# A change to a kernel

A Trainium2 kernel in raw Bass. Each change is traced through the code before it is run; then its result is given, and at the end why.

## The inputs

From the reference program:

~~~python
D_MODEL = 2048
BATCH = 1
SEQ = 256
DEPTH = 1
DEC_BATCH = 8
DEC_SEQ = 8
PAST_LEN = 2048
PAGE_SIZE = 128
N_HEADS = 16
HEAD_DIM = 64
N_KV = 4
GROUP = N_HEADS // N_KV
CMP_LEN = 32
CMP_STRIDE = 16
SEL_BLOCK = 64
SEL_TOP = 16
WINDOW = 512
Q_CHUNK = 64
WIN_QBLK = 128
SSM_WIDTH = D_MODEL // 2
SSM_GROUP = 16
SSM_NGROUPS = SSM_WIDTH // SSM_GROUP
SSM_STATE = 64
D_FF = ((-(-8 * D_MODEL // 3)) + 255) // 256 * 256
Q_COLS = N_HEADS * HEAD_DIM
KV_COLS = N_KV * HEAD_DIM
IN_COLS = Q_COLS + 6 * KV_COLS + 3 * N_HEADS + SSM_WIDTH + 2 * D_MODEL
EPS = 1e-6
NEG = -1e30
FORCE_SCORE = 1e4
kernel_name = 'nsa_s5_gated_hybrid_step'
~~~

The reference program's inputs, by name, type and shape:

~~~text
x_prompt: float32 [1, 256, 2048]
x_sample: float32 [8, 8, 2048]
cache_kv: float32 [1, 160, 128, 4, 4, 64]
state_win: float32 [1, 8, 512, 2, 4, 64]
state_ssm_re: float32 [1, 8, 64, 64]
state_ssm_im: float32 [1, 8, 64, 64]
page_table: int32 [8, 16]
g_mix: float32 [1, 2048]
w_in: float32 [1, 2048, 7728]
w_cmp_pe: float32 [1, 2, 32, 64]
w_cmp_pool: float32 [1, 2, 32]
w_cmp_phi: float32 [1, 2, 64, 64]
w_attn_out: float32 [1, 1024, 2048]
ssm_lam_re: float32 [1, 64, 64]
ssm_lam_im: float32 [1, 64, 64]
ssm_log_dt: float32 [1, 64]
ssm_b_re: float32 [1, 64, 64, 16]
ssm_b_im: float32 [1, 64, 64, 16]
ssm_c_re: float32 [1, 64, 16, 64]
ssm_c_im: float32 [1, 64, 16, 64]
ssm_d: float32 [1, 1024]
w_glu: float32 [1, 1024, 4096]
w_out: float32 [1, 2048, 2048]
g_ffn: float32 [1, 2048]
w_gate: float32 [1, 2048, 5632]
w_up: float32 [1, 2048, 5632]
w_down: float32 [1, 5632, 2048]
g_final: float32 [2048]
~~~

## The kernel

This version passes the check below. Parts that the changes do not touch are left out, as marked.

~~~python
from contextlib import ExitStack, contextmanager
import numpy as np
import concourse.bass as bass
from concourse import mybir
F32 = mybir.dt.float32
F32R = mybir.dt.float32r
I32 = mybir.dt.int32
ALU = mybir.AluOpType
ACT = mybir.ActivationFunctionType
AX_X = mybir.AxisListType.X
P = 128
DM = 2048
SEQ = 256
NB, NQ = 8, 8
NT = SEQ + NB * NQ
KT = DM // P
NH, HD, NKV, GRP = 16, 64, 4, 4
PAST, PAGE = 2048, 128
NPG = PAST // PAGE
WIN = 512
# ... lines 21 to 27 left out
GH = NG // 2
# ... lines 29 to 31 left out
NC_P = 15
# ... lines 33 to 39 left out
def slope(h):
    return float(2.0 ** (-8.0 * (h + 1) / NH))
# ... lines 42 to 51 left out
    bias, valid = [], []
    for qt in range(2):
# ... lines 54 to 65 left out
    for br in range(3):
# ... lines 67 to 75 left out
    at, cols = {}, 0
    for name, a in parts.items():
        at[name] = (cols, cols + a.shape[1])
# ... lines 79 to 90 left out
_, CAT = small_constants()
CW = max(b for _, b in CAT.values())
def build(nc, ins, outs):
# ... lines 94 to 98 left out
    with ExitStack() as ctx:
        def sb(name, shape, dt=F32):
            return ctx.enter_context(nc.sbuf_tensor(name, shape, dt))
        sems, blocks, used = {}, [0], []
        lasting = ("raw_landed", "hi_ready", "split_ready", "tile_full", "bank_free", "stored", "y_stored", "x_spilled", "half_early", "sg_out", "early_")
        def S(name):
            if name not in sems:
                sems[name] = nc.alloc_semaphore(name if name.startswith(lasting) else f"{name}_{blocks[0]}")
            return sems[name]
# ... lines 108 to 114 left out
        PS = [ctx.enter_context(nc.psum_tensor(f"bank{i}", [P, 512], F32)) for i in range(8)]
# ... lines 116 to 119 left out
        oT = sb("oT", [P, 8, NT])
        ysT = sb("ysT", [P, 8, NT])
        gcol = sb("gcol", [P, 48])
        gN = sb("gN", [P, 2, 48])
# ... lines 124 to 129 left out
        rstd = sb("rstd", [P, NT])
# ... lines 131 to 136 left out
        place = {}
# ... lines 138 to 145 left out
            place["arena"] = stack.enter_context(nc.sbuf_tensor(name, [P, size], F32))
        def C(name, rows=P):
            a, b = CAT[name]
            return cst[0:rows, a:b]
        def scratch(region=None, size=None):
            if region is None:
                region, size = place["arena"][:, :], place["size"]
            at = [0]
            def take(width):
                a = at[0]
                at[0] += width
                assert at[0] <= size, at[0]
                return region[:, a:a + width]
            return take
        ident = C("ident")
# ... lines 161 to 269 left out
        kvT = kept.enter_context(nc.sbuf_tensor("kvT", [P, 12, NT], F32))
        qT = kept.enter_context(nc.sbuf_tensor("qT", [P, 8, NT], F32))
        uT = oT
        UTa_flat = ysT[:, :, :].rearrange("p k n -> p (k n)")
        with ExitStack() as alias:
            alias.enter_context(nc.sbuf_tensor("w1_place", [P, 6 * KT * P], F32))
            raw3 = [alias.enter_context(nc.sbuf_tensor(f"half_raw{r}", [P, 8 * P], F32)) for r in range(3)]
            state_par = alias.enter_context(nc.sbuf_tensor("state_par", [P, 2560], F32))
        with ExitStack() as alias:
            alias.enter_context(nc.sbuf_tensor("unit_place", [P, 3840], F32))
# ... lines 280 to 286 left out
        take = scratch()
# ... lines 288 to 296 left out
        TOK = [P, P, NT - 2 * P]
# ... lines 298 to 322 left out
        with program() as block:
# ... lines 324 to 377 left out
            def _(pe):
# ... lines 379 to 383 left out
                def turn_x(k):
# ... lines 385 to 387 left out
                    for t in range(3):
                        tr = nc.tensor.transpose(PS[4 + k % 4][:, t * P:(t + 1) * P], xrow[:, t, k * P:(k + 1) * P], ident)
# ... lines 390 to 417 left out
                for t in range(2):
                    tr = nc.tensor.transpose(PS[4][:, t * 48:(t + 1) * 48], gT[0:48, t * P:(t + 1) * P], ident[0:48, 0:48])
# ... lines 420 to 429 left out
                for a in range(3):
                    tr = nc.tensor.transpose(PS[2][:, a * GH:(a + 1) * GH], lamn[0:GH, a, :], ident[0:GH, 0:GH])
# ... lines 432 to 578 left out
        halves_w.enter_context(nc.sbuf_tensor("halves_place", [P, 4 * 8 * P], F32R))
        mid = halves_w.enter_context(nc.sbuf_tensor("mid", [P, 8192], F32))
        halves_w.enter_context(nc.sbuf_tensor("half_raw_place", [P, 3 * 8 * P], F32))
# ... lines 582 to 600 left out
            def D():
                n = at[0]
                if n == gates.n:
                    return
                at[0] += 1
                pe.wait_ge(S("w_split"), n + 1)
                t, h = n // 2, n % 2
                if h == 0 and t == 1 and gates.t0:
                    pe.wait_ge(S("last_gate_read"), 1)
                if h == 0 and t >= 2:
                    pe.wait_ge(S("gate_read"), t - 1)
                for k in range(8):
                    for m, (w, x) in enumerate(((half_hi, 0), (half_hi, 1), (half_lo, 0))):
                        mm = pe.matmul(PS[t % 2][:, 0:NT], w[h][:, k * P:(k + 1) * P], actr[:, x, 8 * h + k, :],
                                       start=h == 0 and k == 0 and m == 0, stop=h == 1 and k == 7 and m == 2)
                mm.then_inc(S("w_used"), 1)
# ... lines 617 to 623 left out
            def D():
                n = at[0]
                if n == gates.n:
                    return
                at[0] += 1
                if 1 <= n < gates.n - 2:
                    half_load(act, gates, n + 2)
                if done <= n + 1 < gates.n:
                    half_round(act, gates, n + 1)
                if n % 2 == 0 and n >= 2:
                    gate_store(act, gates, n // 2 - 1)
# ... lines 635 to 644 left out
            def D():
                n = at[0]
                if n == gates.n:
                    return
                at[0] += 1
                if n % 2 == 0 and n >= 2:
                    gate_out(dve, gates, n // 2 - 1)
                if done <= n + 1 < gates.n:
                    half_rest(dve, n + 1)
# ... lines 654 to 656 left out
        inner.enter_context(nc.sbuf_tensor("state_par_place", [P, 2560], F32))
# ... lines 658 to 661 left out
        take = scratch()
# ... lines 663 to 687 left out
        EB = [take_ys(256).rearrange("p (r s c) -> p r s c", r=2, s=L) for _ in range(4)]
# ... lines 689 to 701 left out
        with program() as block:
# ... lines 703 to 748 left out
            def _(pe):
                D = dense_pe(pe, gates)
                D()
                for r in range(2):
                    for t in range(8):
                        tr = nc.tensor.transpose(PS[4 + 2 * r + t // 4][:, (t % 4) * P:(t % 4 + 1) * P],
                                                 Cn[:, r, t, :, :].rearrange("p d s -> p (d s)"), ident)
                tr.then_inc(S("ct_full"), 1)
                for r in range(2):
                    for t in range(2):
                        tr = nc.tensor.transpose(PS[3][:, (2 * r + t) * P:(2 * r + t + 1) * P], h0n[:, r, t, :], ident)
# ... lines 760 to 763 left out
                def turn_pair(m):
# ... lines 765 to 768 left out
                    for r in range(2):
                        tr = nc.tensor.transpose(bank[:, r * P:(r + 1) * P], EB[m % 4][:, r].rearrange("p s c -> p (s c)"), ident)
# ... lines 771 to 917 left out
                def link(ins):
                    order[0] += 1
                    ins.then_inc(S("s5_order"), 1)
                    dve.wait_ge(S("s5_order"), order[0])
# ... lines 922 to 1075 left out
        take = scratch(mid[:, :], 8192)
        kvp = take(3 * 1536).rearrange("p (t n) -> p t n", t=3)
        Sb = [take(4 * SEQ).rearrange("p (h k) -> p h k", h=4) for _ in range(2)]
        Pc = take(512).rearrange("p (h c) -> p h c", h=NH)
# ... lines 1080 to 1088 stand in the diff
        Gr = take(2 * P).rearrange("p (g n c) -> p g n c", g=2, n=4)
        kcT = take(32).rearrange("p (g c) -> p g c", g=2)
        Vbd = take(4 * 256).rearrange("p (g n d) -> p g n d", g=4, n=4)
# ... lines 1092 to 1098 stand in the diff
        QP, RQ = 4, 4
        NQUAD = NPG // QP
        EARLY = 2 * QP
        x_flat, ys_flat = (buf[:, :, :].rearrange("p k n -> p (k n)") for buf in (xT, ysT))
# ... lines 1103 to 1109 stand in the diff
        u_v = [kvp[:, 0, 768 + 512 * br:1024 + 512 * br] for br in range(2)]
        n_pool = cache_kv.shape[1]
        page_rows = cache_kv[0].rearrange("n t a g d -> n t (a g d)")
        def load_page(sp, dst, n, landed):
            b, q, j = n // NPG, n // QP % NQUAD, n % QP
            n = b * NPG + j * NQUAD + q
# ... lines 1116 to 1122 left out
        with program() as block:
# ... lines 1124 to 1174 left out
            def _(act):
                act.wait_ge(S("last_gate_read"), 1)
                act.dma_start(sg_dram[:, MG_S5 - 1, :], sgb[1]).then_inc(S("sg_out1"), 16)
                for n, (t, c) in enumerate(kv_turns):
                    if n % 2:
                        act.wait_ge(S("turn_full"), n + 1)
                        nc.scalar.copy(kvp[0:TOK[t], t, c * 512:(c + 1) * 512], PS[4 + n % 4][0:TOK[t], :]).then_inc(S("turned_act"), 1)
# ... lines 1182 to 1188 left out
                nc.scalar.activation(Gp[:, :, 0:NC_P], pl[:, :, 0:NC_P], ACT.Gelu_apprx_tanh).then_inc(S("pgelu_ready"), 1)
                D()
                for qt in range(2):
                    act.wait_ge(S("pc_shifted"), qt + 1)
                    nc.scalar.activation(Sc, Sc, ACT.Exp).then_inc(S("pc_exp"), 1)
                    D()
                    if qt == 0:
                        D()
# ... lines 1197 to 1213 stand in the diff
                        if m == 0:
# ... lines 1215 to 1221 stand in the diff
            @block.tensor
            def _(pe):
                for n, (t, c) in enumerate(kv_turns):
                    if n >= 4:
                        pe.wait_ge(S(("turned_dve", "turned_act")[n % 2]), n // 2 - 1)
                    for j in range(4):
                        tr = nc.tensor.transpose(PS[4 + n % 4][0:TOK[t], j * P:(j + 1) * P], kvT[:, 4 * c + j, t * P:t * P + TOK[t]], ident)
                    tr.then_inc(S("turn_full"), 1)
# ... lines 1230 to 1247 left out
                for qt in range(2):
                    for g, n in ((2 * c + i, n) for c in range(2) for n in range(4) for i in range(2)):
                        h, a = 4 * g + n, (g % 2) * 64
                        mm = pe.matmul(PS[(6, 2)[g % 2]][:, h * 32:h * 32 + NC_P], qT[a:a + 64, (g // 2) * 4 + n, qt * P:(qt + 1) * P],
                                       kcT[a:a + 64, g // 2, 0:NC_P], start=True, stop=True)
                    mm.then_inc(S("pcs_full"), 1)
                    D()
                    if qt == 0:
                        D()
                    pe.wait_ge(S("pc_ready"), qt + 1)
                    for g in range(4):
# ... lines 1259 to 1317 stand in the diff
                dve.wait_ge(S("sg_out1"), 16 * ((MG_S5 - 1) // 2))
                V.tensor_tensor(sgb[1], PS[1][:, 0:NT], rstd[:, :], ALU.mult).then_inc(S("last_gate_read"), 1)
                order = [0]
                def link(ins):
                    order[0] += 1
                    ins.then_inc(S("p_order"), 1)
                    dve.wait_ge(S("p_order"), order[0])
                for n, (t, c) in enumerate(kv_turns):
                    if n % 2 == 0:
                        dve.wait_ge(S("turn_full"), n + 1)
                        V.tensor_copy(kvp[0:TOK[t], t, c * 512:(c + 1) * 512], PS[4 + n % 4][0:TOK[t], :]).then_inc(S("turned_dve"), 1)
# ... lines 1329 to 1333 left out
                for v in range(2):
                    V.tensor_scalar(pl[:, 2 * v:2 * v + 2, 0:NC_P], parts[:, 2 * v:2 * v + 2, 0, 0:NC_P], pec[:, v:v + 1], None, ALU.add).then_inc(S("p_order"), 1)
# ... lines 1336 to 1348 left out
                for qt in range(2):
                    dve.wait_ge(S("pcs_full"), qt + 1)
                    bias = C("biascp")[:, qt * 240:(qt + 1) * 240].rearrange("p (h c) -> p h c", h=NH)
                    valid = C("validcp")[:, qt * NC_P:(qt + 1) * NC_P].unsqueeze(1).broadcast_to([P, NH, NC_P])
                    for par in range(2):
                        for g in (par, par + 2):
                            hs = slice(4 * g, 4 * g + 4)
                            ins = V.tensor_tensor(Sc[:, hs, :], PS[(6, 2)[par]][:, :].rearrange("p (h c) -> p h c", h=NH)[:, hs, 0:NC_P],
                                                  bias[:, hs, :], ALU.add)
                    link(ins)
                    link(V.tensor_reduce(cm, Sc, AX_X, ALU.max))
                    V.tensor_tensor(Sc, Sc, cm.unsqueeze(2).broadcast_to([P, NH, NC_P]), ALU.subtract).then_inc(S("pc_shifted"), 1)
                    D()
                    if qt == 0:
# ... lines 1363 to 1414 stand in the diff
                used.clear()
# ... lines 1416 to 1419 left out
        take = scratch()
        take_ys = scratch(ys_flat, 8 * NT)
        spare = (CAT["distp"][0], CAT["validcp"][1])
# ... lines 1423 to 1429 stand in the diff
            quad[q] = take(QP * 1024).rearrange("p (j n) -> p j n", j=QP)
# ... lines 1431 to 1455 left out
        Pcs = take_c(NC_S)
# ... lines 1457 to 1466 stand in the diff
            aF = alias.enter_context(nc.sbuf_tensor("actF", [P, 2 * KT * NT], F32))
# ... lines 1468 to 1473 left out
        take = scratch()
# ... lines 1475 to 1492 left out
        outputs = [(y_prompt[0, 0:P], P), (y_prompt[0, P:SEQ], P), (y_sample.rearrange("b t d -> (b t) d"), TOK[2])]
        LAST = FC - 1
        SUM = [PS[7], PS[2], PS[3]]
        def page_wait(eng, n):
            loads = n // RP + (n % RP >= EARLY)
            if loads:
                eng.wait_ge(S(f"page_landed{n % RP // 2}"), 32 * loads)
# ... lines 1500 to 1506 stand in the diff
            n = NQUAD * t + q
            return ((0, 1) if n == 0 else (n + 1,)) if t < 2 and n + 1 < NU else ()
# ... lines 1509 to 1518 stand in the diff
                    for u in range(turns_of[key[0]]):
                        TURN[key[0], key[1], turns_of[key[0]] * key[2] + u] = len(TURN)
            u = [tuple(("u", n, 0) for n in scored_before(t, q)) for q in range(NQUAD)]
            for key in (*u[0], ("keys", f, 0), *u[1], ("keys", f, 1), ("window", m, 0), ("new", m, 0), *u[2], ("keys", f, 2),
                        *u[3], ("keys", f, 3)):
                if key[1] is not None:
                    SCORE[key] = len(SCORE)
        with program() as block:
# ... lines 1527 to 1630 left out
            def _(pe):
                def turn_bank(*key):
                    n = TURN[key]
                    if n >= 2:
                        pe.wait_ge(S("turn_copied"), n - 1)
                    return PS[6 + n % 2]
# ... lines 1637 to 1641 left out
                def turn_and_pool(b, q):
                    for pair in range(2):
                        bank = turn_bank("keys", b, 2 * q + pair)
                        for j in range(2):
                            n = (b * NQUAD + q) * QP + 2 * pair + j
                            page_wait(pe, n)
                            for g in range(2):
                                tr = nc.tensor.transpose(bank[:, (2 * j + g) * P:(2 * j + g + 1) * P],
# ... lines 1650 to 1664 left out
                def turn_pooled(b):
                    bank = turn_bank("pooled", b, 0)
                    pe.wait_ge(S("pooled_kept"), b + 1)
                    for a in range(4):
                        tr = nc.tensor.transpose(bank[:, a * P:(a + 1) * P], pq[:, a * P:(a + 1) * P], ident)
                    tr.then_inc(S("turned"), 1)
                def unit_scores(n):
                    br, g = units[n]
                    a = (g % 2) * 64
                    bank = score_bank("u", n, 0)
                    for h in range(4):
                        mm = pe.matmul(bank[:, h * P:(h + 1) * P], u_q[a:a + 64, (g // 2) * 4 + h, :], u_k[br][a:a + 64, g // 2, :],
                                       start=True, stop=True)
# ... lines 1678 to 1703 stand in the diff
                    for n in scored_before(t, q):
                        unit_scores(n)
                def behind(t, q):
                    if turned_before(t, q) is not None:
                        unit_out(turned_before(t, q))
                    if (t, q) == (2, 0):
                        unit_out(NU - 1)
                def scores(b, q):
                    bank = score_bank("keys", b, q)
                    pe.wait_ge(S("turn_copied"), TURN["keys", b, 2 * q + 1] + 1)
# ... lines 1714 to 1716 left out
                def turn_p(k, n):
                    bank = turn_bank("p", k, n)
                    pe.wait_ge(S("p_ready"), 2 * k + (1 if n < 4 else 2))
                    if n < 5:
                        for j in range(4):
                            src = Ss[k % 3][:, (4 * n + j) * P:(4 * n + j + 1) * P] if n < 4 else Sws[k % 2][:, j * P:(j + 1) * P]
                            tr = nc.tensor.transpose(bank[:, j * P:(j + 1) * P], src, ident)
                    else:
                        nc.tensor.transpose(bank[0:NQ, 0:P], Ss[k % 3][:, PAST:PAST + NQ], ident)
                        tr = nc.tensor.transpose(bank[0:NQ, P:2 * P], Sws[k % 2][:, WIN:WIN + NQ], ident)
                    tr.then_inc(S("turned"), 1)
                def times_v(m, k):
                    pe.wait_ge(S("turn_copied"), TURN["p", m, k] + 1)
                    if k == 4 and m >= 2:
                        pe.wait_ge(S(f"wv_landed{m % 2}"), 48 * (m // 2))
                    if k == 0:
                        pe.wait_ge(S("v_kept"), NQUAD * (m + 1))
# ... lines 1734 to 1740 stand in the diff
                            for g in range(NKV):
# ... lines 1742 to 1750 left out
                def turn_od(k):
                    pe.wait_ge(S("od_ready"), k + 1)
                    nc.tensor.transpose(PS[5][:, P:2 * P], ods[k % 2].rearrange("p u d -> p (u d)"), ident).then_inc(S("odT_full"), 1)
                def compress(m):
                    pe.wait_ge(S("turn_copied"), TURN["pooled", m, 0] + 1)
# ... lines 1756 to 1767 left out
                def turn_recent(m):
# ... lines 1769 to 1772 left out
                    for pair in range(2):
                        bank = turn_bank("window", m, pair)
                        for j in range(2):
                            for g in range(2):
                                tr = nc.tensor.transpose(bank[:, (2 * j + g) * P:(2 * j + g + 1) * P],
# ... lines 1778 to 1804 left out
                def turn_y(n):
# ... lines 1806 to 1809 left out
                    for j in range(4):
                        tr = nc.tensor.transpose(bank[:, j * P:j * P + TOK[t]], yn[0:TOK[t], t, (4 * c + j) * P:(4 * c + j + 1) * P],
                                                 ident[0:TOK[t], 0:TOK[t]])
                    tr.then_inc(S("turned"), 1)
                for t in range(NB):
# ... lines 1815 to 1844 left out
                    turn_and_pool(f, 2)
# ... lines 1846 to 1854 stand in the diff
                    if with_y:
# ... lines 1856 to 1951 left out
                def turn_rows(n):
# ... lines 1953 to 1955 left out
                    for t in range(3):
                        for j in range(4):
                            tr = nc.tensor.transpose(PS[4 + t][0:TOK[t], j * P:(j + 1) * P], xr[:, 4 * n + j, t * P:t * P + TOK[t]], ident)
# ... lines 1959 to 1972 left out
            def _(act):
                def turned(*key):
                    n = TURN[key]
                    act.wait_ge(S("turned"), n + 1)
                    return PS[6 + n % 2]
# ... lines 1978 to 1984 left out
                def copy_p(k, n):
# ... lines 1986 to 1988 left out
                    else:
                        act.wait_ge(S("u_full"), NU)
                    if n < 5:
                        nc.scalar.copy(PT2[n % 2], bank[:, :]).then_inc(S("turn_copied"), 1)
                    else:
                        nc.scalar.copy(PT2[n % 2][0:NQ, 0:256], bank[0:NQ, 0:256]).then_inc(S("turn_copied"), 1)
                A = nc.scalar
                def unit_exp(n):
                    act.wait_ge(S("u_max"), n + 1)
                    for h in range(4):
                        ins = A.activation(u_s[n % 2][:, h, :], u_s[n % 2][:, h, :], ACT.Exp, bias=u_max[:, n, h:h + 1], accum_out=u_sum[:, n, h:h + 1])
                    ins.then_inc(S("u_exp"), 1)
                def copy_unit(n):
                    bank = turned("u", n, 0)
# ... lines 2003 to 2011 stand in the diff
                def exp_behind(t, q):
                    for n in scored_before(t, q):
                        unit_exp(n)
                def gelu(m):
                    bank = turned("pooled", m, 0)
# ... lines 2017 to 2021 left out
                    ins.then_inc(S("turn_copied"), 1)
# ... lines 2023 to 2060 left out
                for t in range(NB):
# ... lines 2062 to 2085 left out
                    if k is not None:
                        copy_p(k, 2)
# ... lines 2088 to 2096 stand in the diff
                        gelu_y(0)
                        gelu_y(1)
# ... lines 2099 to 2118 left out
                def gate_sigmoid(c):
                    act.wait_ge(S(f"sgb_back{c}"), 16)
                    A.activation(gb[c % 3], gb[c % 3], ACT.Sigmoid).then_inc(S("sgb_ready"), 1)
                def during_glu(i, s):
# ... lines 2123 to 2127 left out
                        act.wait_ge(S("m_ready"), t - 1)
# ... lines 2129 to 2135 stand in the diff
                        branch_sigmoid(t - 13)
                def round_m(t):
                    act.wait_ge(S("m_ready"), KT + t + 1)
                    A.copy(actr[:, 0, t, :], xT[:, t, :]).then_inc(S("m_rounded"), 1)
                def branch_sigmoid(c):
                    act.wait_ge(S(f"sga_back{c}"), 16)
                    A.activation(ga[:, 4 * c:4 * c + 4, :], ga[:, 4 * c:4 * c + 4, :], ACT.Sigmoid).then_inc(S("sga_ready"), 1)
# ... lines 2143 to 2246 left out
            def _(dve):
                V = nc.vector
                order = [0]
                def link(ins):
                    order[0] += 1
                    ins.then_inc(S("s_order"), 1)
                    dve.wait_ge(S("s_order"), order[0])
# ... lines 2254 to 2257 left out
                def keep_pooled(b):
                    dve.wait_ge(S("pool_full"), NQUAD * (b + 1))
                    if b:
                        dve.wait_ge(S("turned"), TURN["pooled", b - 1, 0] + 1)
                    V.tensor_copy(pq, PS[b % 2][:, :]).then_inc(S("pooled_kept"), 1)
                def unit_bias(n):
                    br, g = units[n]
                    bank = scored("u", n, 0)
                    s = u_s[n % 2]
                    if n >= 2:
                        dve.wait_ge(S("turned"), TURN["u", n - 2, 0] + 1)
                    for h in range(4):
                        ins = V.scalar_tensor_tensor(out=s[:, h, :], in0=dist0, scalar=-slope(4 * g + h), in1=bank[:, h * P:(h + 1) * P],
                                                     op0=ALU.mult, op1=ALU.add)
# ... lines 2272 to 2293 stand in the diff
                        dve.wait_ge(S("early_bias"), 16)
                    if q == 0 and b >= 3:
                        dve.wait_ge(S("turned"), TURN["p", b - 3, 5] + 1)
                    if q == 0 and b == 2:
                        dve.wait_ge(S("u_full"), NU)
                    V.tensor_tensor(Ss[b % 3][:, q * 512:(q + 1) * 512], bank[:, :], kbs[:, q * 512:(q + 1) * 512], ALU.add).then_inc(S("score_read"), 1)
                def compressed_max(m):
                    dve.wait_ge(S("cs_full"), m + 1)
                    link(V.tensor_tensor(Pcs, PS[4][:, 0:NC_S], C("biascs"), ALU.add))
                    V.tensor_reduce(mx3[:, 0:1], Pcs, AX_X, ALU.max, negate=True).then_inc(S("cmax_ready"), 1)
# ... lines 2304 to 2349 left out
                def combine(k):
                    rs3, od = rs3s[k % 2], ods[k % 2]
                    dve.wait_ge(S("p_ready"), 2 * k + 2)
# ... lines 2353 to 2364 left out
                for t in range(NB):
                    f, m, k = (b if 0 <= b < NB else None for b in (t, t - 1, t - 2))
# ... lines 2367 to 2374 stand in the diff
                        compressed_scale(m)
# ... lines 2376 to 2382 left out
                    bias_ahead(t, 3)
# ... lines 2384 to 2391 stand in the diff
                    if m is not None and not with_y:
                        maxima(m)
                    keep_scores(f, 3)
                    if with_y:
                        rest_y(2)
                        rest_y(3)
                        dve.wait_ge(S("v_kept"), NQUAD * NB)
# ... lines 2399 to 2537 left out
    arrays, ins, outs = {}, [], []
# ... lines 2539 to 2544 left out
        ins.append(ap[0] if name in _MATRICES else ap)
# ... lines 2546 to 2550 left out
~~~

## The check

Each version is built for the chip and then run in the instruction-level simulator with its race detector on. The run must end, and the outputs must be finite and agree with the reference within bounds. A version can fail by a data race, a semaphore race, a deadlock, NaN or inf, wrong values, a read of memory that it has not written, or a refusal by the build. The simulator fills memory that was never written with NaN and refuses most reads of bytes that still belong to an earlier tile.

## Change 1, to the kernel above

~~~diff
--- before.py
+++ after.py
@@ -1080,9 +1080,6 @@
         PcT = take(512)
         take = scratch()
         PTs = [take(4 * SEQ).rearrange("p (b h q) -> p b h q", b=2, h=4) for _ in range(2)]
-        top2b = place["size"]
-        oacc = [place["arena"][:, top2b - 1024 * (t + 1):top2b - 1024 * t].rearrange("p (h d) -> p h d", h=NH) for t in range(2)]
-        ot = [take(256).rearrange("p (h d) -> p h d", h=4) for _ in range(2)]
         nmx, rs, wgt = (take(64).rearrange("p (n h) -> p n h", h=4) for _ in range(3))
         pl = take(2 * 2 * 16).rearrange("p (a c) -> p a c", a=4)
         Gp = take(4 * 32).rearrange("p (a c) -> p a c", a=4)
@@ -1092,7 +1089,7 @@
         cm, cs_, cw = (take(NH) for _ in range(3))
         Sc = take(NH * NC_P).rearrange("p (h c) -> p h c", h=NH)
         take(2048)
-        work = [(1, br, c, s) for br in range(2) for c in range(2) for s in range(2)]
+        work = [(br, c, s) for c in range(2) for s in range(2) for br in range(2)]
         NW = len(work)
         kv_turns = [(t, c) for t in range(3) for c in (0, 1, 2)]
         gates = gates_p
@@ -1103,7 +1100,7 @@
         qst = [ys_flat[:, b * 128:(b + 1) * 128].rearrange("p (g r) -> p g r", g=2) for b in range(NB)]
         wns = [x_flat[:, v * 2048:(v + 1) * 2048].rearrange("p (t n) -> p t n", t=4) for v in range(2)]
         vnews = [x_flat[:, 4096 + v * 512:4096 + (v + 1) * 512].rearrange("p (a n) -> p a n", a=2) for v in range(2)]
-        units = [(br, g) for br in range(2) for g in range(NKV)]
+        units = [(br, g) for g in range(NKV) for br in range(2)]
         NU = len(units)
         u_q = unit_in[:, 0:1024].rearrange("p (h q) -> p h q", h=8)
         u_k = [unit_in[:, 1280 + 512 * br:1536 + 512 * br].rearrange("p (c k) -> p c k", c=2) for br in range(2)]
@@ -1197,17 +1194,15 @@
                     act.wait_ge(S("pct_full"), qt + 1)
                     nc.scalar.copy(PcT, PS[7][:, :]).then_inc(S("pct_copied"), 1)
                     D()
-                D()
                 for n in range(NW + 1):
                     if n < NW:
-                        KE = P * (work[n][0] + 1)
+                        D()
                         for h in range(4):
                             if h % 2 == 0:
                                 act.wait_ge(S("pmax_ready"), 2 * n + h // 2 + 1)
-                            ins = nc.scalar.activation(Sb[n % 2][:, h, 0:KE], Sb[n % 2][:, h, 0:KE], ACT.Exp,
+                            ins = nc.scalar.activation(Sb[n % 2][:, h, :], Sb[n % 2][:, h, :], ACT.Exp,
                                                        bias=nmx[:, n, h:h + 1], accum_out=rs[:, n, h:h + 1])
-                        ins.then_inc(S("p_ready"), 1)
-                        D()
+                        ins.then_inc(S("p_exp"), 1)
                     if n >= 1:
                         m = n - 1
                         act.wait_ge(S("pt_full"), m + 1)
@@ -1215,7 +1210,7 @@
                             act.wait_ge(S("stored"), 6 * 16)
                         if m >= 2:
                             act.wait_ge(S("o_full"), m - 1)
-                        for kb in range(work[m][0] + 1):
+                        for kb in range(2):
                             ins = nc.scalar.copy(PTs[m % 2][:, kb].rearrange("p h q -> p (h q)"), PS[4 + kb][:, :])
                         ins.then_inc(S("pt_copied"), 1)
                 end_act(act, gates)
@@ -1259,59 +1254,59 @@
                         tr = nc.tensor.transpose(PS[7][:, g * P:(g + 1) * P], Pc[:, 4 * g:4 * g + 4, :].rearrange("p h c -> p (h c)"), ident)
                     tr.then_inc(S("pct_full"), 1)
                     D()
-                    pe.wait_ge(S("pct_copied"), qt + 1)
-                    if qt:
-                        pe.wait_ge(S("pco_done"), qt)
-                    for g in range(4):
-                        mm = pe.matmul(PS[4 + g // 2][:, (g % 2) * 256:(g % 2 + 1) * 256], PcT[:, g * P:(g + 1) * P],
-                                       Vbd[:, g].rearrange("p n d -> p (n d)"), start=True, stop=True)
-                    mm.then_inc(S("pco_full"), 1)
-                D()
-                pe.wait_ge(S("pco_done"), 2)
+                    if qt == 0:
+                        pe.wait_ge(S("pct_copied"), 1)
+                        for k in range(8):
+                            mm = pe.matmul(PS[4 + k // 4][:, (k % 4) * P:(k % 4 + 1) * P], Vbd[:, k // 2, 2 * (k % 2):2 * (k % 2) + 2, :].rearrange("p n d -> p (n d)"),
+                                           PcT[:, (k // 2) * P:(k // 2 + 1) * P], start=True, stop=True)
+                        mm.then_inc(S("pco_full"), 1)
+                def compressed_part(c, s, bank):
+                    for i in range(2):
+                        g = 2 * c + i
+                        pe.matmul(bank[:, i * P:(i + 1) * P], Vbd[:, g, 2 * s:2 * s + 2, :].rearrange("p n d -> p (n d)"), PcT[:, g * P:(g + 1) * P],
+                                  start=i == 0, stop=False)
+                def unit_values(m):
+                    br, c, s = work[m]
+                    bank = PS[6 + m // 2 % 2]
+                    if br == 0:
+                        if m >= 4:
+                            pe.wait_ge(S("o_kept"), m // 2 - 1)
+                        compressed_part(c, s, bank)
+                    pe.wait_ge(S("pt_copied"), m + 1)
+                    for kb in range(2):
+                        for i in range(2):
+                            at = 768 + 512 * br + (2 * c + i) * 64
+                            for e in range(2):
+                                mm = pe.matmul(bank[64 * e:64 * (e + 1), i * P:(i + 1) * P], kvp[:, kb, at:at + 64], PTs[m % 2][:, kb, 2 * i + e, :],
+                                               start=False, stop=br == 1 and kb == 1 and i == 1)
+                    mm.then_inc(S("o_full"), 1)
+                pe.wait_ge(S("pct_copied"), 2)
+                pe.wait_ge(S("pco_done"), 1)
                 for n in range(NW + 2):
                     if n < NW:
-                        qt, br, c, s = work[n]
-                        KE = P * (qt + 1)
+                        br, c, s = work[n]
                         if n:
                             pe.wait_ge(S("s_read"), 2 * n)
                         for j in range(2):
                             for pair in range(2):
                                 a = pair * 64
-                                mm = pe.matmul(PS[2 + pair][:, j * 256:j * 256 + KE],
-                                               qT[a:a + 64, 4 * c + 2 * s + j, qt * P:(qt + 1) * P],
-                                               kvT[a:a + 64, 4 + 4 * br + c, 0:KE], start=True, stop=True)
+                                mm = pe.matmul(PS[2 + pair][:, j * 256:(j + 1) * 256],
+                                               qT[a:a + 64, 4 * c + 2 * s + j, P:2 * P],
+                                               kvT[a:a + 64, 4 + 4 * br + c, 0:SEQ], start=True, stop=True)
                                 if j:
                                     mm.then_inc(S("s_full"), 1)
                         D()
                     if 1 <= n <= NW:
                         m = n - 1
-                        qt = work[m][0]
                         pe.wait_ge(S("p_ready"), m + 1)
                         if m:
                             pe.wait_ge(S("pt_copied"), m)
-                        for kb in range(qt + 1):
+                        for kb in range(2):
                             for h in range(4):
                                 tr = nc.tensor.transpose(PS[4 + kb][:, h * P:(h + 1) * P], Sb[m % 2][:, h, kb * P:(kb + 1) * P], ident)
                         tr.then_inc(S("pt_full"), 1)
                     if n >= 2:
-                        m = n - 2
-                        qt, br, c, s = work[m]
-                        pe.wait_ge(S("pt_copied"), m + 1)
-                        if m >= 2:
-                            pe.wait_ge(S("o_done"), m - 1)
-                        for h in range(4):
-                            g = 2 * c + h // 2
-                            for kb in range(qt + 1):
-                                mm = pe.matmul(PS[6 + m % 2][:, h * 64:(h + 1) * 64], PTs[m % 2][:, kb, h, :],
-                                               kvp[:, kb, (768 if br == 0 else 1280) + g * 64:(768 if br == 0 else 1280) + (g + 1) * 64],
-                                               start=kb == 0, stop=kb == qt)
-                        mm.then_inc(S("o_full"), 1)
-                pe.wait_ge(S("o_done"), NW)
-                for c in range(2):
-                    for j in range(4):
-                        tr = nc.tensor.transpose(PS[2 + c][:, j * P:(j + 1) * P],
-                                                 oacc[1][:, 2 * (4 * c + j):2 * (4 * c + j) + 2, :].rearrange("p h d -> p (h d)"), ident)
-                    tr.then_inc(S("ot_full"), 1)
+                        unit_values(n - 2)
             @block.vector
             def _(dve):
                 V = nc.vector
@@ -1363,52 +1358,53 @@
                         D()
                     dve.wait_ge(S("pc_exp"), qt + 1)
                     link(V.tensor_reduce(cs_, Sc, AX_X, ALU.add))
-                    V.tensor_tensor(Pc[:, :, 0:NC_P], Sc, valid, ALU.mult).then_inc(S("pc_ready"), 1)
+                    V.tensor_tensor(Pc[:, :, 0:NC_P], Sc, valid, ALU.mult).then_inc(S("pc_masked"), 1)
+                    link(V.reciprocal(cs_, cs_))
+                    link(V.tensor_tensor(cw, cs_, gN[:, qt, 0:NH], ALU.mult))
+                    dve.wait_ge(S("pc_masked"), qt + 1)
+                    V.tensor_tensor(Pc[:, :, 0:NC_P], Pc[:, :, 0:NC_P], cw.unsqueeze(2).broadcast_to([P, NH, NC_P]), ALU.mult).then_inc(S("pc_ready"), 1)
                     D()
-                    link(V.reciprocal(cs_, cs_))
-                    if qt:
-                        dve.wait_ge(S("pco_done"), qt)
-                    link(V.tensor_tensor(cw, cs_, gN[:, qt, 0:NH], ALU.mult))
-                    dve.wait_ge(S("pco_full"), qt + 1)
-                    for b in range(2):
-                        ins = V.tensor_tensor(oacc[qt][:, 8 * b:8 * b + 8, :], PS[4 + b][:, :].rearrange("p (h d) -> p h d", h=8),
-                                              cw[:, 8 * b:8 * b + 8].unsqueeze(2).broadcast_to([P, 8, 64]), ALU.mult)
-                    ins.then_inc(S("pco_done"), 1)
-                D()
-                dve.wait_ge(S("pco_done"), 2)
+                    if qt == 0:
+                        dve.wait_ge(S("pco_full"), 1)
+                        for b in range(2):
+                            ins = V.tensor_copy(oT[:, 4 * b:4 * b + 4, 0:P], PS[4 + b][:, :].rearrange("p (k q) -> p k q", k=4))
+                        ins.then_inc(S("pco_done"), 1)
+                def unit_bias(n):
+                    br, c, s = work[n]
+                    if n >= 2:
+                        dve.wait_ge(S("pt_full"), n - 1)
+                    for pair in range(2):
+                        dve.wait_ge(S("s_full"), 2 * n + pair + 1)
+                        for h in (2 * pair, 2 * pair + 1):
+                            ins = V.scalar_tensor_tensor(out=Sb[n % 2][:, h, :], in0=C("distp"), scalar=-slope(4 * (2 * c + pair) + 2 * s + h % 2),
+                                                         in1=PS[2 + pair][:, (h % 2) * 256:(h % 2 + 1) * 256], op0=ALU.mult, op1=ALU.add)
+                        ins.then_inc(S("s_read"), 1)
+                        dve.wait_ge(S("s_read"), 2 * n + pair + 1)
+                        V.tensor_reduce(nmx[:, n, 2 * pair:2 * pair + 2], Sb[n % 2][:, 2 * pair:2 * pair + 2, :], AX_X, ALU.max, negate=True)\
+                            .then_inc(S("pmax_ready"), 1)
+                def unit_scale(n):
+                    br, c, s = work[n]
+                    dve.wait_ge(S("p_exp"), n + 1)
+                    link(V.reciprocal(rs[:, n, :], rs[:, n, :]))
+                    gains = gN[:, 1, (br + 1) * NH + 8 * c:(br + 1) * NH + 8 * c + 8].rearrange("p (g n) -> p g n", g=2)[:, :, 2 * s:2 * s + 2]
+                    link(V.tensor_tensor(wgt[:, n, :].rearrange("p (g n) -> p g n", g=2), rs[:, n, :].rearrange("p (g n) -> p g n", g=2), gains, ALU.mult))
+                    for h in range(4):
+                        ins = V.tensor_scalar(Sb[n % 2][:, h, :], Sb[n % 2][:, h, :], wgt[:, n, h:h + 1], None, ALU.mult)
+                    ins.then_inc(S("p_ready"), 1)
+                def keep_values(j):
+                    br, c, s = work[2 * j]
+                    dve.wait_ge(S("o_full"), 2 * j + 2)
+                    V.tensor_copy(oT[:, 4 * c + s:4 * c + s + 3:2, P:2 * P], PS[6 + j % 2][:, 0:2 * P].rearrange("p (i q) -> p i q", i=2))\
+                        .then_inc(S("o_kept"), 1)
                 for n in range(NW + 2):
                     if n < NW:
-                        qt, br, c, s = work[n]
-                        KE = P * (qt + 1)
-                        if n >= 2:
-                            dve.wait_ge(S("pt_full"), n - 1)
-                        for pair in range(2):
-                            dve.wait_ge(S("s_full"), 2 * n + pair + 1)
-                            for h in (2 * pair, 2 * pair + 1):
-                                ins = V.scalar_tensor_tensor(out=Sb[n % 2][:, h, 0:KE], in0=C("distp")[:, SEQ - KE:SEQ], scalar=-slope(4 * (2 * c + pair) + 2 * s + h % 2),
-                                                             in1=PS[2 + pair][:, (h % 2) * 256:(h % 2) * 256 + KE], op0=ALU.mult, op1=ALU.add)
-                            ins.then_inc(S("s_read"), 1)
-                            dve.wait_ge(S("s_read"), 2 * n + pair + 1)
-                            V.tensor_reduce(nmx[:, n, 2 * pair:2 * pair + 2], Sb[n % 2][:, 2 * pair:2 * pair + 2, 0:KE], AX_X, ALU.max, negate=True)\
-                                .then_inc(S("pmax_ready"), 1)
+                        unit_bias(n)
                         D()
-                    if n >= 2:
-                        m = n - 2
-                        qt, br, c, s = work[m]
-                        dve.wait_ge(S("o_full"), m + 1)
-                        dve.wait_ge(S("p_ready"), m + 1)
-                        link(V.reciprocal(rs[:, m, :], rs[:, m, :]))
-                        gains = gN[:, qt, (br + 1) * NH + 8 * c:(br + 1) * NH + 8 * c + 8].rearrange("p (g n) -> p g n", g=2)[:, :, 2 * s:2 * s + 2]
-                        link(V.tensor_tensor(wgt[:, m, :].rearrange("p (g n) -> p g n", g=2), rs[:, m, :].rearrange("p (g n) -> p g n", g=2), gains, ALU.mult))
-                        link(V.tensor_tensor(ot[m % 2], PS[6 + m % 2][:, 0:256].rearrange("p (h d) -> p h d", h=4),
-                                             wgt[:, m, :].unsqueeze(2).broadcast_to([P, 4, 64]), ALU.mult))
-                        held_o = oacc[qt][:, 8 * c:8 * c + 8, :].rearrange("p (g n) d -> p g n d", g=2)[:, :, 2 * s:2 * s + 2, :]
-                        V.tensor_tensor(held_o, held_o, ot[m % 2].rearrange("p (g n) d -> p g n d", g=2), ALU.add).then_inc(S("o_done"), 1)
+                        unit_scale(n)
+                    if n >= 3 and n % 2:
+                        keep_values((n - 3) // 2)
                 gate_out(dve, gates, gates.n // 2 - 1)
-                for c in range(2):
-                    dve.wait_ge(S("ot_full"), c + 1)
-                    V.tensor_copy(oT[:, 4 * c:4 * c + 4, P:2 * P], PS[2 + c][:, :].rearrange("p (j q) -> p j q", j=4)).then_inc(S("ot_ready"), 1)
-                dve.wait_ge(S("ot_ready"), 2)
+                dve.wait_ge(S("o_kept"), NW // 2)
             @block.gpsimd
             def _(pool):
                 nc.clear_and_free_semaphores(used)
@@ -1423,7 +1419,6 @@
         take_c = scratch(cst[:, CAT["biascp"][0]:spare[1]], spare[1] - CAT["biascp"][0])
         take_g = scratch(cst[:, CAT["gatesel"][0]:CAT["gatesel"][1]], CAT["gatesel"][1] - CAT["gatesel"][0])
         dist0 = C("distp")[:, P:2 * P]
-        oacc0 = oacc[0]
         RP = RQ * QP
         quad = [None] * RQ
         for q in (1, 0):
@@ -1457,10 +1452,8 @@
         pcT = C("distp")[:, 0:P]
         ods = [take_g(P).rearrange("p (u d) -> p u d", u=2) for _ in range(2)]
         imp0, imp1, msk = (take_c(NBLK) for _ in range(3))
-        take(1024)
         u_s = [PT2[v].rearrange("p (h k) -> p h k", h=4) for v in range(2)]
         u_t = Sws[1][:, 0:512]
-        u_o = rstd[:, 0:256].rearrange("p (h d) -> p h d", h=4)
         u_max, u_sum, u_wgt = (take_g(4 * NU).rearrange("p (n h) -> p n h", h=4) for _ in range(3))
         last.close()
         with ExitStack() as alias:
@@ -1500,7 +1493,7 @@
             else:
                 eng.wait_ge(S(f"early_quad{n // QP}"), 16 * QP)
         TURN, SCORE = {}, {}
-        turns_of = {"keys": 2, "window": 2, "p": 1, "y": 1, "pooled": 1, "u": 1, "o": 1}
+        turns_of = {"keys": 2, "window": 2, "p": 1, "y": 1, "pooled": 1, "u": 1}
         def turned_before(t, q):
             return NQUAD * t + q - 1 if t < 2 and (t or q) else None
         def scored_before(t, q):
@@ -1509,10 +1502,9 @@
         for t in range(NB + 2):
             f, m, k = (b if 0 <= b < NB else None for b in (t, t - 1, t - 2))
             y = 0 if t == NB - 1 else None
-            o = 0 if t == 2 else None
             order = (("u", turned_before(t, 0), 0), ("keys", f, 0), ("u", turned_before(t, 1), 0), ("keys", f, 1),
                      ("p", k, 0), ("p", k, 1), ("window", m, 0), ("p", k, 2), ("u", turned_before(t, 2), 0), ("keys", f, 2),
-                     ("o", o, 0), ("o", o, 1), ("p", k, 3), ("y", y, 0), ("y", y, 1), ("p", k, 4), ("y", y, 2), ("u", turned_before(t, 3), 0), ("keys", f, 3),
+                     ("p", k, 3), ("y", y, 0), ("y", y, 1), ("p", k, 4), ("y", y, 2), ("u", turned_before(t, 3), 0), ("keys", f, 3),
                      ("y", y, 3), ("p", k, 5), ("u", NU - 1 if t == 1 else None, 0), ("pooled", f, 0), ("y", y, 4), ("y", y, 5))
             for key in order if t < NB else (("window", m, 0), *(("p", k, n) for n in range(6))):
                 if key[1] is not None:
@@ -1678,26 +1670,20 @@
                     mm.then_inc(S("score_full"), 1)
                 def turn_unit(n):
                     bank = turn_bank("u", n, 0)
-                    pe.wait_ge(S("u_exp"), n + 1)
+                    pe.wait_ge(S("u_scaled"), n + 1)
                     for h in range(4):
                         tr = nc.tensor.transpose(bank[:, h * P:(h + 1) * P], u_s[n % 2][:, h, :], ident)
                     tr.then_inc(S("turned"), 1)
                 def unit_out(n):
                     br, g = units[n]
                     pe.wait_ge(S("turn_copied"), TURN["u", n, 0] + 1)
-                    if n:
-                        pe.wait_ge(S("u_done"), n)
+                    if br == 0 and g:
+                        pe.wait_ge(S("u_done"), g)
                     for h in range(4):
-                        mm = pe.matmul(PS[5][:, 256 + h * 64:256 + (h + 1) * 64], u_t[:, h * P:(h + 1) * P], u_v[br][:, g * 64:(g + 1) * 64],
-                                       start=True, stop=True)
+                        at = 256 + (h // 2) * P
+                        mm = pe.matmul(PS[5][64 * (h % 2):64 * (h % 2 + 1), at:at + P], u_v[br][:, g * 64:(g + 1) * 64], u_t[:, h * P:(h + 1) * P],
+                                       start=br == 0 and h < 2, stop=br == 1 and h >= 2)
                     mm.then_inc(S("u_full"), 1)
-                def turn_prompt(c):
-                    bank = turn_bank("o", 0, c)
-                    pe.wait_ge(S("u_done"), NU)
-                    for j in range(4):
-                        tr = nc.tensor.transpose(bank[:, j * P:(j + 1) * P],
-                                                 oacc0[:, 2 * (4 * c + j):2 * (4 * c + j) + 2, :].rearrange("p h d -> p (h d)"), ident)
-                    tr.then_inc(S("turned"), 1)
                 def ahead_of(t, q):
                     if turned_before(t, q) is not None:
                         turn_unit(turned_before(t, q))
@@ -1734,7 +1720,7 @@
                         if m:
                             pe.wait_ge(S("so_done"), m)
                         else:
-                            pe.wait_ge(S("u_done"), NU)
+                            pe.wait_ge(S("u_done"), NKV)
                     for br in ((0,) if k < 4 else (1,) if k == 4 else (0, 1)):
                         out = PS[5][:, br * 64:(br + 1) * 64]
                         for j in range(4 if k < 5 else 1):
@@ -1846,9 +1832,6 @@
                     behind(t, 2)
                     if m is not None:
                         compressed_values(m)
-                    if t == 2:
-                        for c in range(2):
-                            turn_prompt(c)
                     if k is not None:
                         turn_p(k, 3)
                         times_v(k, 2)
@@ -2003,9 +1986,6 @@
                     if n:
                         act.wait_ge(S("u_full"), n)
                     A.copy(u_t, bank[:, :]).then_inc(S("turn_copied"), 1)
-                def copy_prompt(c):
-                    bank = turned("o", 0, c)
-                    A.copy(oT[:, 4 * c:4 * c + 4, 0:P], bank[:, :].rearrange("p (j q) -> p j q", j=4)).then_inc(S("turn_copied"), 1)
                 def copy_ahead(t, q):
                     if turned_before(t, q) is not None:
                         copy_unit(turned_before(t, q))
@@ -2088,9 +2068,6 @@
                     copy_ahead(t, 2)
                     copy_keys(f, 2)
                     exp_behind(t, 2)
-                    if t == 2:
-                        for c in range(2):
-                            copy_prompt(c)
                     if k is not None:
                         copy_p(k, 3)
                     if with_y:
@@ -2129,7 +2106,7 @@
                     A.activation(sG[s], PS[2 * s + 1][:, 0:NT], ACT.Sigmoid).then_inc(S("sigmoid_ready"), 1)
                     if t == 9:
                         act.wait_ge(S("so_done"), NB)
-                        act.wait_ge(S("turn_copied"), TURN["o", 0, 1] + 1)
+                        act.wait_ge(S("u_done"), NKV)
                         for n in range(2):
                             A.copy(o_hi[:, 4 * n:4 * n + 4, :], oT[:, 4 * n:4 * n + 4, :]).then_inc(S("o_rounded"), 1)
                     if t >= 13:
@@ -2272,22 +2249,28 @@
                     ins.then_inc(S("score_read"), 1)
                     dve.wait_ge(S("score_read"), SCORE["u", n, 0] + 1)
                     V.tensor_reduce(u_max[:, n, :], s, AX_X, ALU.max, negate=True).then_inc(S("u_max"), 1)
-                def unit_add(n):
+                def unit_scale(n):
                     br, g = units[n]
                     dve.wait_ge(S("u_exp"), n + 1)
                     link(V.reciprocal(u_sum[:, n, :], u_sum[:, n, :]))
                     link(V.tensor_tensor(u_wgt[:, n, :], u_sum[:, n, :], gN[:, 0, (br + 1) * NH + 4 * g:(br + 1) * NH + 4 * g + 4], ALU.mult))
-                    dve.wait_ge(S("u_full"), n + 1)
-                    link(V.tensor_tensor(u_o, PS[5][:, 256:512].rearrange("p (h d) -> p h d", h=4),
-                                         u_wgt[:, n, :].unsqueeze(2).broadcast_to([P, 4, 64]), ALU.mult))
-                    V.tensor_tensor(oacc0[:, 4 * g:4 * g + 4, :], oacc0[:, 4 * g:4 * g + 4, :], u_o, ALU.add).then_inc(S("u_done"), 1)
-                    dve.wait_ge(S("u_done"), n + 1)
+                    for h in range(4):
+                        ins = V.tensor_scalar(u_s[n % 2][:, h, :], u_s[n % 2][:, h, :], u_wgt[:, n, h:h + 1], None, ALU.mult)
+                    ins.then_inc(S("u_scaled"), 1)
+                def unit_keep(g):
+                    dve.wait_ge(S("u_full"), 2 * g + 2)
+                    V.tensor_tensor(oT[:, 2 * g:2 * g + 2, 0:P], oT[:, 2 * g:2 * g + 2, 0:P],
+                                    PS[5][:, 256:512].rearrange("p (k q) -> p k q", k=2), ALU.add).then_inc(S("u_done"), 1)
                 def bias_ahead(t, q):
-                    n = NQUAD * t + q - 2
-                    if t < 2 and n >= 0:
-                        unit_add(n)
+                    x = NQUAD * t + q
+                    if 1 <= x < NU:
+                        unit_scale(x)
+                    if x >= 3 and x % 2 and x // 2 <= NKV:
+                        unit_keep((x - 3) // 2)
                     for n in scored_before(t, q):
                         unit_bias(n)
+                    if x == 0:
+                        unit_scale(0)
                 def keep_scores(b, q):
                     bank = scored("keys", b, q)
                     if q == 0 and b == 0:
@@ -2367,8 +2350,6 @@
                     with_y = t == NB - 1
                     bias_ahead(t, 0)
                     keep_scores(f, 0)
-                    if t == 2:
-                        unit_add(NU - 1)
                     bias_ahead(t, 1)
                     if m is not None:
                         compressed_max(m)
@@ -2384,8 +2365,6 @@
                     if m is not None:
                         choose(m)
                     keep_pooled(f)
-                    if t == 1:
-                        unit_add(NU - 2)
                     if with_y:
                         rest_y(0)
                         rest_y(1)
~~~

### Trace

1. Hunks, in order.
- Prompt scratch: `oacc` and `ot` go, so `nmx` and the takes after it start 512 columns lower.
- `work` becomes `(br, c, s)` with `br` innermost; `units` becomes `n = 2g + br`.
- ACT: one `D()` removed, one moved ahead of the Exp; Exp increments `p_exp`.
- PE: compressed values only at qt 0, in PS[4]/PS[5]; `compressed_part` and `unit_values` accumulate in PS[6]/PS[7]; final transposes go.
- DVE: `Pc` is scaled before its transpose; `unit_scale` and `keep_values` are added; `pc_masked`, `p_ready`, `o_kept`.
- Sample program: `oacc0`, `u_o`, a bare `take(1024)` and the "o" turns go. PE uses PS[5] columns 256:512. ACT waits `u_done`. DVE gets `unit_scale`, `unit_keep`, `u_scaled`.

2. Scratch. `nmx` now starts at column 2048, just above the two 1024-wide `PTs`. NW is 8, so 32 of each 64 columns are used. Is anything else alive in 2048:2560? ACT waits `stored` for 6*16 around its `PTs` write, and the old `ot` was written after that wait, whereas `nmx` may now be earlier. The source of those DMAs is left out. The printed lines show no overlap. `take(1024)` had no result, and no later printed take depends on it.

3. Head mapping in the prompt. Unit n has br = n % 2 and pair j = n // 2. The old transpose put head 2k+e in slot k, half e. `unit_values` handles head 4(2c+i)+2s+e, so k = 4c+2i+s. `oT[:, 4*c+s:4*c+s+3:2, ...]` gives 4c+s and 4c+s+2; for c=s=1 that is 5 and 7, inside 8. `Sb` index 2*pair+e matches `PTs[..., 2*i+e, :]`. The `at` value 768+512*br equals the old 768 or 1280. `Vbd[:, g, 2s:2s+2]` as stationary is [128, 128] with rows (n c), and `PcT` has the same rows. The mapping closes.

4. Written bits in PS[6]. `compressed_part` has `start=i == 0`: 128 output partitions, so all four quadrants of the bank are cleared. The i=1 matmul finds columns 128:256 clear and overwrites. Per the Trainium skill's page on PSUM, a matmul without the first flag then adds where bits are set. Both halves e, both kb and both br therefore add to the compressed part. Between m=0 and m=1 PE writes only PS[2..5] and PS[0]/[1]. The i=0 columns never see `stop=True`; that page says `last_mm` behaves as 0x0, so on the chip this is harmless.

5. Bank reuse. m=4 returns to PS[6] and waits `o_kept >= 1`; m=6 returns to PS[7] and waits 2. `keep_values(0)` runs at n=3 after `o_full >= 2`, and the last, j=3, at n=9 after 8. First use of PS[6] follows `pc_ready` 2, after DVE has read the second scores; PS[7] is covered by `pct_copied` 2, and PS[4]/PS[5] by `pco_done` 1.

6. Can the prompt loop lock? Middle trip n=3: PE scores(3) need `s_read` 6 from DVE bias(2). Transposing unit 2 needs `p_ready` 3 from DVE trip 2, which needs ACT Exp(2). `unit_values(1)` needs `pt_copied` 2 from ACT trip 2, which needs `pt_full` 2 from PE trip 2. DVE at n=3 needs Exp(3), whose ACT trip begins after copy of unit 1. `keep_values(0)` then needs PE trip 3, which asks nothing of DVE past bias(3). At n=9 only PE trip 9 is needed. No cycle.

7. Buffers there. `Sb[n % 2]` is rewritten by bias(n) only after `pt_full >= n-1`, so unit n-2 is transposed. `PTs` is rewritten after `o_full >= m-1`. `Pc`: mask, `pc_masked`, in-place multiply, `pc_ready`; the second trip rewrites it after `pco_full` 1, which PE issues after reading `Pc`. `link` orders `cs_` and `cw`. The multiply is by a per-query factor, so scaling before the product with V gives the same value.

8. `D()` counts. Each of PE, ACT and DVE loses exactly one call, the one after the qt loop, so they stay matched. Printed calls afterwards are 5 in the qt loop and 8 in the unit loop, with others partly left out. Do they still reach `gates.n`? A shortfall would leave `gate_out(dve, gates, gates.n // 2 - 1)` waiting. `gates.n` and the hidden calls are left out, so this stays open. ACT now calls D before Exp(n), and DVE calls it between bias and scale; DVE's `half_rest` needs ACT's rounding of the same call, which precedes Exp(n). No loop appears.

9. qt 0 part. k is slot g*2+s; `Vbd[:, k // 2, 2*(k % 2)...]` fits. Eight complete products fill two banks, and the copy puts them in `oT[:, 4b:4b+4, 0:P]`. `uT = oT` has its printed role in the earlier program; any read of it here is left out. The old code too wrote `oT` in this program, though only P:2P and at the end.

10. Sample PS[5]. For br=0, h=0 clears quadrants 0-1 and h=1 clears 2-3. h=2 and h=3 write columns 384:512 with bits clear. br=1 adds. Head 4g+h lands in slot 2g+h//2, half h%2, matching `unit_keep`. Does another start in PS[5] fall between units 2g and 2g+1? `times_v` waits `u_done` 4, and `turn_od` follows it. The bank of `compressed_values` is left out; the compressed scores are read from PS[4].

11. Sample schedule, x = 4t+q. x=0: bias 0, bias 1, scale 0. x=1: scale 1, bias 2. PE turns unit x-1 at x after `u_scaled >= x`, given by DVE at x-1. scale(x) needs Exp(x), done by ACT at x-1. `unit_keep` runs at x = 3, 5, 7, 9 for g = 0..3, needing `u_full` 2, 4, 6, 8; `unit_out(x-1)` at x provides 2, 4, 6 one trip earlier, and `unit_out(7)` at (2,0) provides 8. `unit_out(2)` at x=3 waits `u_done` 1 from DVE's start of x=3; `unit_out(6)` waits 3 from x=7. At x=11, `x // 2` = 5 stops the calls. No cycle.

12. Sample buffers. `u_s[n % 2]` is rewritten after unit n-2 is turned; `u_t` is rewritten after `u_full >= n`. `copy_p` into `PT2` keeps its `u_full` NU wait. `oT[:, :, 0:P]` exists from the prompt program, and ACT rounds it after `u_done` 4, the last add.

13. Operands. Stationary [128, 64], moving [128, 128], output at partition 0 or 64: column tiles the Trainium skill's page on TensorE allows. DVE has at most one PSUM input per instruction.

14. Weighing: no printed line shows a fault. The `D()` total and region 2048:2560 are unseen risks. The riskiest new access is the long-lived accumulation in PS[6]/PS[7] and PS[5], closed by `o_kept >= m//2 - 1` and `u_done >= g`. The forecast is a pass.

Verdict before the run: it passes the check (chance of passing: 79 in 100).

### Result

The version passed the check. It also gave the right result on a Trainium2 chip.

## Why change 1 passed

A near version failed with a data race:

~~~text
PsumBankConflict: PSUM bank conflict (core 0): PE WRITE(bank5) and the earlier DVE READ(bank5) both use PSUM bank 5, partitions 0-31, and nothing orders them: the earlier instruction is DVE instruction #800 and engine PE is only synchronized with DVE instructions through #792.
Prior Instruction I-15424 : DVE TensorTensor wait:S[u_full_3]>=2 out=[dt.float32@oT_set:[[2560, 128], [320, 2], [1, 128]]] in=[dt.float32@oT_set:[[2560, 128], [320, 2], [1, 128]], dt.float32@bank5_set:[[512, 128], [1, 256]]] op=AluOpType.add  update:S[u_done_3]++1
[cut]
~~~

From that version to this one:

~~~diff
--- before.py
+++ after.py
@@ -1678,8 +1678,8 @@
                     br, g = units[n]
                     pe.wait_ge(S("turn_copied"), TURN["u", n, 0] + 1)
-                    if br == 0 and g >= 2:
-                        pe.wait_ge(S("u_done"), g - 1)
+                    if br == 0 and g:
+                        pe.wait_ge(S("u_done"), g)
                     for h in range(4):
-                        at = 256 * (g % 2) + (h // 2) * P
+                        at = 256 + (h // 2) * P
                         mm = pe.matmul(PS[5][64 * (h % 2):64 * (h % 2 + 1), at:at + P], u_v[br][:, g * 64:(g + 1) * 64], u_t[:, h * P:(h + 1) * P],
                                        start=br == 0 and h < 2, stop=br == 1 and h >= 2)
@@ -2261,5 +2261,5 @@
                     dve.wait_ge(S("u_full"), 2 * g + 2)
                     V.tensor_tensor(oT[:, 2 * g:2 * g + 2, 0:P], oT[:, 2 * g:2 * g + 2, 0:P],
-                                    PS[5][:, 256 * (g % 2):256 * (g % 2) + 256].rearrange("p (k q) -> p k q", k=2), ALU.add).then_inc(S("u_done"), 1)
+                                    PS[5][:, 256:512].rearrange("p (k q) -> p k q", k=2), ALU.add).then_inc(S("u_done"), 1)
                 def bias_ahead(t, q):
                     x = NQUAD * t + q
~~~

The easiest place to break is bank 5, where PE accumulates each group and DVE reads it back. `unit_keep(g)` reads `PS[5][:, 256:512]` after `u_full >= 2 * g + 2`. The next group's first matmul writes the same bank with a start. The line that holds it is `if br == 0 and g: pe.wait_ge(S("u_done"), g)`: group g starts only after g reads are complete.

The near version alternated column halves (`256 * (g % 2)`) and waited only `if br == 0 and g >= 2`, for `u_done >= g - 1`. Group 1 had no wait, and later groups ran one read ahead. The message shows a DVE add waiting `u_full_3 >= 2`, which is `unit_keep(0)`, against an unordered PE write to bank 5, partitions 0-31. That write is likely the first matmul of group 1. Disjoint columns do not help. The Trainium skill's PSUM page gives the rule: two engines must be kept apart by bank and quadrant, not by address. The message applies the same rule. `u_done` counts finished reads, so the full count orders the pair.

In the prompt program, alternating PS[6] and PS[7] with `o_kept >= m//2 - 1` gives real double buffering, because the two are different banks.

The trace in hindsight. The forecast was right. Steps 10 and 11 decided it: step 10 followed the bits in bank 5, and step 11 found `unit_out(2)` waiting `u_done` 1 and `unit_out(6)` waiting 3. Step 5 did the same for PS[6] and PS[7]. Steps 2, 8, 9 and 10 left doubts on unprinted lines: the region 2048:2560, the `D()` total, reads of `uT`, and the bank of `compressed_values`. The pass settles them for the checker, and the chip gave the right result as well. Step 14 named both accumulations and their waits, but did not say that column halves of one bank would need the same wait.

To carry over. When a change accumulates on PE in a bank that DVE drains, check that the next group's first matmul waits for the last read of that whole bank and quadrant; alternating column halves does not replace the wait, while alternating banks moves it to the group that returns to the same bank.
